# Hybrid transformer layer: modulated norms, windowed attention, state-space branch, gated MLP

A Trainium2 kernel in Tile, and a series of changes to it. Each change is traced through the code, then its result is given.

The kernel runs 1024 rows through one layer in two halves of 512, with each fp32 operand of the large products split into a high and a low part and multiplied by `mm3`. TensorE accumulates in the PSUM tags `mm` and `sm`, four banks each, while ScalarE and VectorE evacuate, activate and normalise. SBUF is a few large tiles (`FR`, `FP`, `FA`, `WV`, then `FB`, later `GR` and `GF`) that `view` cuts by KiB offset; `Ring` hands out fixed slots by call number modulo the slot count, and small vectors come from `M`. The residual rows go to DRAM in `x1_d` and return in the last block of the MLP. Accesses to overlapping bytes are ordered by tracked dependencies in the order of the code, so a slot that is reused keeps only what was written into it last.

## The inputs

The reference program's inputs, by name, type and shape:

~~~text
x: float32 [1, 1024, 1024]
c: float32 [1, 1024]
ada_w: float32 [1, 1024, 6144]
ada_b: float32 [1, 6144]
norm1: float32 [1, 1024]
w_in: float32 [1, 1024, 2312]
conv_w: float32 [1, 4, 1024]
conv_b: float32 [1, 1024]
dt_bias: float32 [1, 8]
A_log: float32 [1, 8]
D_skip: float32 [1, 8]
sinks: float32 [1, 8]
attn_out_norm: float32 [1, 512]
ssm_out_norm: float32 [1, 512]
w_o: float32 [1, 1024, 1024]
norm2: float32 [1, 1024]
w_gate_up: float32 [1, 1024, 5632]
w_down: float32 [1, 2816, 1024]
rel_bias: float32 [32, 8]
final_norm: float32 [1024]
~~~

## The kernel

This version passes the check below.

~~~python
from contextlib import ExitStack
import concourse.bass as bass
import concourse.tile as tile
from concourse import mybir
from concourse._compat import with_exitstack
F32 = mybir.dt.float32
F32R = mybir.dt.float32r
AF = mybir.ActivationFunctionType
ALU = mybir.AluOpType
AX = mybir.AxisListType
PSUM = bass.MemoryType.PSUM
DRAM = bass.MemoryType.DRAM
P = 128
D = 1024
KT = 8
NF = 22
MOD_ROWS = (3, 3, 3, 3, 2, 2, 0, 0)
GATE2 = (2, 0)
WARM = (16, 5)
EPS = 1e-6
NEG = -1e30
C_C, C_ADAB, C_N1, C_N2, C_AON, C_SON, C_CW, C_CB = 0, 8, 56, 64, 72, 76, 80, 112
K_ID, K_TRI, K_STR, K_ONE, K_SEL, K_OH, K_MASK = 0, 128, 256, 384, 512, 524, 908
K_N = 1292
FP_MISC = 1536
FR_N, FP_N, FA_N, FB_N, GR_N, GF_N = 109 * 256 + 128, FP_MISC + 3072, 70 * 256 + 8, 6480, 44 * 256, 50 * 256
FBLOCKS = [list(range(a, b)) for a, b in ((0, 4), (4, 6), (6, 10), (10, 14), (14, 18), (18, 22))]
@with_exitstack
def hymba_layer(ctx: ExitStack, tc: tile.TileContext, x, ada01, ada_rest, w_qk, w_vz, w_xbc,
                w_o, w_gu, w_dn, prm, bc, rel, adab_g, fnorm, cst, out):
    nc = tc.nc
    PS = ctx.enter_context(tc.tile_pool(name="ps", bufs=4, space=PSUM))
    DR = ctx.enter_context(tc.tile_pool(name="dr", bufs=1, space=DRAM))
    p_main = ctx.enter_context(tc.tile_pool(name="p_main", bufs=1))
    FR = p_main.tile([P, FR_N], F32R, name="FR")
    FP = p_main.tile([P, FP_N], F32, name="FP")
    def view(t, kb, shape):
        o, n = int(kb * 256), 1
        for d in shape:
            n *= d
        v = t[:, o:o + n]
        if len(shape) == 2:
            v = v.rearrange("p (a b) -> p a b", a=shape[0])
        elif len(shape) == 3:
            v = v.rearrange("p (a b c) -> p a b c", a=shape[0], b=shape[1])
        return v
    class Ring:
        def __init__(self, slots):
            self.slots, self.i = slots, 0
        def __call__(self, shape):
            t, kb = self.slots[self.i % len(self.slots)]
            self.i += 1
            return view(t, kb, shape)
    def ring_at(t, kb, size, n):
        return Ring([(t, kb + size * i) for i in range(n)])
    def dma(out, in_):
        tc.keep_in_program_order(nc.sync.dma_start(out, in_))
    def mm_bank(name):
        return PS.tile([P, 512], F32, tag="mm", bufs=4, name=name)
    def sm_bank(name):
        return PS.tile([P, 512], F32, tag="sm", bufs=4, name=name)
    def sub(out, a, b):
        nc.vector.tensor_tensor(out=out, in0=a, in1=b, op=ALU.subtract)
    def mul(out, a, b):
        nc.vector.tensor_tensor(out=out, in0=a, in1=b, op=ALU.mult)
    def add(out, a, b):
        nc.vector.tensor_tensor(out=out, in0=a, in1=b, op=ALU.add)
    def split(h, l, raw):
        nc.scalar.copy(h, raw)
        sub(l, raw, h.bitcast(F32))
    def mm3(ps, lh, ll, rh, rl, first, last):
        nc.tensor.matmul(ps, lhsT=lh, rhs=rh, start=first, stop=False)
        nc.tensor.matmul(ps, lhsT=lh, rhs=rl, start=False, stop=False)
        nc.tensor.matmul(ps, lhsT=ll, rhs=rh, start=False, stop=last)
    off = [0]
    def M(n):
        off[0] += n
        assert off[0] <= FP_MISC
        return FP[:, off[0] - n:off[0]]
    rings = {}
    def ring(shape, tag, bufs):
        n = 1
        for d in shape:
            n *= d
        if tag not in rings:
            rings[tag] = [[M(n) for _ in range(bufs)], 0]
        r = rings[tag]
        r[1] += 1
        ap = r[0][(r[1] - 1) % bufs]
        return ap if len(shape) == 1 else ap.rearrange("p (a b) -> p a b", a=shape[0])
    p_f1 = ExitStack()
    FA = p_f1.enter_context(tc.tile_pool(name="p_f1a", bufs=1)).tile([P, FA_N], F32, name="FA")
    p_w = tc.tile_pool(name="p_w", bufs=1)
    WV = p_w.__enter__().tile([P, 5 * 1296], F32R, name="WV")
    raw_ring = ring_at(FP, FP_MISC / 256, 4, 3)
    ws_ring = ring_at(FR, 80, 8, 3)
    xa_t = [view(FA, 4 * t, [D]) for t in range(8)]
    scale_ring = ring_at(FA, 52, 4, 3)
    shift_ring = Ring([(FA, 52), (FA, 10)])
    hf_ring = ring_at(FA, 48, 2, 2)
    gacc_ring = ring_at(FA, 66.03125, 1, 2)
    th_ring = ring_at(FA, 66.03125, 2, 2)
    sq_full = view(FR, 100, [D])
    kc = M(K_OH)
    pt = M(120)
    dma(pt, prm)
    nc.scalar.dma_start(kc, cst[:, 0:K_OH])
    bcb = M(32)
    ident, tri = kc[:, K_ID:K_ID + P], kc[:, K_TRI:K_TRI + P]
    strict, ones = kc[:, K_STR:K_STR + P], kc[:, K_ONE:K_ONE + P]
    mhalf = M(8)
    nc.vector.memset(mhalf, -0.5)
    def rstd_of(ss, n, name, count, eps=EPS):
        r = ring([count], f"rstd{count}", 4)
        nc.vector.tensor_scalar(out=r, in0=ss, scalar1=1.0 / n, scalar2=eps, op0=ALU.mult, op1=ALU.add)
        nc.gpsimd.tensor_tensor(out=r, in0=r, in1=mhalf[:, 0:count], op=ALU.pow)
        return r
    def load_norm_x(t):
        xt = xa_t[t]
        dma(xt, x[t * P:(t + 1) * P, :])
        return xt
    def norm_rows(xt, name):
        ss = ring([1], "ss1", 4)
        nc.scalar.activation(sq_full, xt, AF.Square, accum_out=ss)
        r = rstd_of(ss, D, "r_" + name, 1)
        nc.vector.tensor_scalar(out=xt, in0=xt, scalar1=r, scalar2=None, op0=ALU.mult)
    cond = M(8)
    th8 = M(8)
    nc.scalar.activation(th8, pt[:, C_C:C_C + 8], AF.Tanh, scale=0.5)
    nc.vector.scalar_tensor_tensor(out=cond, in0=th8, scalar=1.0, in1=pt[:, C_C:C_C + 8], op0=ALU.add, op1=ALU.mult)
    nc.vector.tensor_scalar(out=cond, in0=cond, scalar1=0.5, scalar2=None, op0=ALU.mult)
    sel = [kc[:, K_SEL + j:K_SEL + j + 1] for j in range(4)]
    delta = kc[:, K_SEL + 4:K_SEL + 12]
    dtb, dskip, sinkb = bcb[:, 0:8], bcb[:, 16:24], bcb[:, 24:32]
    sh1 = M(8)
    g1 = M(8)
    nb1, nb2 = M(8), M(8)
    for nb, nc_, sec in ((nb1, C_N1, 1), (nb2, C_N2, 4)):
        cb = C_ADAB + 8 * sec
        nc.vector.scalar_tensor_tensor(out=nb, in0=pt[:, cb:cb + 8], scalar=1.0, in1=pt[:, nc_:nc_ + 8], op0=ALU.add, op1=ALU.mult)
    def split_h(h, hf, copy):
        copy(h[:, 0], hf)
        sub(h[:, 1], hf, h[:, 0].bitcast(F32))
    def h_tile(h, xts, kt, g, sh, hf, name, banks, copy, fill=0):
        ps = banks("ps_" + name)
        for i in range(4):
            nc.tensor.transpose(ps[:, i * P:(i + 1) * P], xts[i][:, kt * P:(kt + 1) * P], ident)
            if fill:
                keep_warm(fill)
        if sh is None:
            nc.scalar.activation(hf, ps, AF.Copy, scale=g[:, kt:kt + 1])
        else:
            nc.scalar.activation(hf, ps, AF.Identity, scale=g[:, kt:kt + 1], bias=sh[:, kt:kt + 1])
        split_h(h, hf, copy)
    def wtiles(shape):
        n = 1
        for d in shape:
            n *= d
        raw = raw_ring(shape)
        hl = ws_ring([2, n])
        h, l = hl[:, 0], hl[:, 1]
        if len(shape) == 2:
            h, l = (v.rearrange("p (a b) -> p a b", a=shape[0]) for v in (h, l))
        return raw, h, l
    def load_w(src, shape):
        raw, h, l = wtiles(shape)
        dma(raw, src)
        split(h, l, raw)
        return h, l
    def ada_load(sec, kt, ring_):
        blk = ring_([8, P])
        dma(blk, ada01[sec, kt])
        return blk
    def ada_block(sec, kt, blk, dst, norm_col=0, nb=None):
        a = gacc_ring([2, P])
        for kk in range(8):
            j = kk % 2
            if kk < 2:
                nc.vector.tensor_scalar(out=a[:, j], in0=blk[:, kk], scalar1=cond[:, kk:kk + 1], scalar2=None, op0=ALU.mult)
            else:
                nc.vector.scalar_tensor_tensor(out=a[:, j], in0=blk[:, kk], scalar=cond[:, kk:kk + 1], in1=a[:, j], op0=ALU.mult, op1=ALU.add)
        add(a[:, 0], a[:, 0], a[:, 1])
        ps = mm_bank(f"ps_gv{sec}_{kt}")[:, 0:1]
        nc.tensor.matmul(ps, lhsT=a[:, 0], rhs=ones[:, 0:1], start=True, stop=True)
        k = slice(kt, kt + 1)
        if nb is None:
            add(dst[:, k], ps, pt[:, C_ADAB + 8 * sec + kt:C_ADAB + 8 * sec + kt + 1])
        else:
            nc.vector.tensor_scalar(out=dst[:, k], in0=ps, scalar1=pt[:, norm_col + kt:norm_col + kt + 1], scalar2=nb[:, k], op0=ALU.mult, op1=ALU.add)
    qkw = [view(FR, 80 + 5 * kt, [2, 640]) if kt < 4 else view(WV, 1296 / 256 * (kt - 3), [2, 640]) for kt in range(KT)]
    def scale_load(kt):
        blk = ada_load(1, kt, scale_ring)
        raw = raw_ring([640])
        dma(raw, w_qk[kt])
        return blk, raw
    def scale_step(kt, blk, raw):
        ada_block(1, kt, blk, g1, C_N1, nb1)
        split(qkw[kt][:, 0], qkw[kt][:, 1], raw)
    def qk_banks(half):
        return [sm_bank(f"qk{half}_{f}") for f in range(4)] + [mm_bank(f"qk{half}_4")]
    def qk_mm(acc, h, kt):
        for f in range(5):
            fs = slice(f * P, (f + 1) * P)
            mm3(acc[f], qkw[kt][:, 0, fs], qkw[kt][:, 1, fs], h[:, 0], h[:, 1], kt == 0, kt == KT - 1)
    hts = [[view(FR, 32 * half + 4 * kt, [2, 512]) for kt in range(KT)] for half in range(2)]
    qk = [view(FA, 56.03125, [5, 512]), view(FA, 0, [5, 512])]
    hfa = [view(FA, 32 + 2 * kt, [512]) for kt in range(KT)]
    def h0_tile(kt):
        h_tile(hts[0][kt], xa, kt, g1, None, hfa[kt], f"h0_{kt}", mm_bank, nc.scalar.copy)
    def shift_step(kt):
        ada_block(0, kt, ada_load(0, kt, shift_ring), sh1)
        k = slice(kt, kt + 1)
        nc.scalar.copy(shr[:, kt, 0:1], sh1[:, k])
        sub(shr[:, kt, 1:2], sh1[:, k], shr[:, kt, 0:1].bitcast(F32))
    def h1_tile(kt):
        h_tile(hts[1][kt], xb, kt, g1, sh1, hf_ring([512]), f"h1_{kt}", mm_bank, nc.scalar.copy)
    shr = view(FR, 108, [8, 2])
    warm = mm_bank("warm")
    def keep_warm(n):
        for i in range(n):
            nc.tensor.matmul(warm[:, 0:P], lhsT=ident, rhs=ident, start=True, stop=True)
    blk0 = ada_load(1, 0, scale_ring)
    xa = [load_norm_x(t) for t in range(4)]
    raw0 = raw_ring([640])
    dma(raw0, w_qk[0])
    keep_warm(WARM[0])
    ada_block(1, 0, blk0, g1, C_N1, nb1)
    for t in range(4):
        norm_rows(xa[t], f"xa{t}")
    acc5 = qk_banks(0)
    h_tile(hts[0][0], xa, 0, g1, None, hfa[0], "h0_0", mm_bank, nc.scalar.copy, WARM[1])
    split(qkw[0][:, 0], qkw[0][:, 1], raw0)
    scale_step(1, *scale_load(1))
    nc.scalar.dma_start(bcb, bc.partition_broadcast(P))
    for kt in range(KT):
        if kt == 4:
            xb = [load_norm_x(t) for t in range(4, 8)]
            for t in range(4):
                norm_rows(xb[t], f"xb{t}")
        if kt + 1 < KT:
            h0_tile(kt + 1)
        else:
            h1_tile(0)
        qk_mm(acc5, hts[0][kt], kt)
        if kt + 2 < KT:
            scale_step(kt + 2, *scale_load(kt + 2))
        else:
            shift_step(kt + 2 - KT)
    for f in range(5):
        nc.scalar.copy(qk[0][:, f], acc5[f])
    acc5 = qk_banks(1)
    for kt in range(KT):
        if kt + 1 < KT:
            h1_tile(kt + 1)
        qk_mm(acc5, hts[1][kt], kt)
        if kt + 2 < KT:
            shift_step(kt + 2)
        nc.scalar.activation(hfa[kt], hfa[kt], AF.Identity, bias=sh1[:, kt:kt + 1])
        split_h(hts[0][kt], hfa[kt], nc.scalar.copy)
    nc.vector.tensor_scalar(out=bcb[:, 16:24], in0=bcb[:, 16:24], scalar1=0.5, scalar2=None, op0=ALU.mult)
    aneg = M(8)
    nc.scalar.activation(aneg, bcb[:, 8:16], AF.Exp)
    nc.vector.tensor_scalar(out=aneg, in0=aneg, scalar1=-1.0, scalar2=None, op0=ALU.mult)
    aneg4 = M(32).rearrange("p (r h) -> p r h", r=4)
    for r in range(4):
        nc.vector.tensor_scalar(out=aneg4[:, r], in0=aneg, scalar1=1.0 if r < 2 else -1.0, scalar2=None, op0=ALU.mult)
    for f in range(5):
        nc.scalar.copy(qk[1][:, f], acc5[f])
    qkb = M(8)
    qkr = view(FA, 66.03125, [640])
    pss = [mm_bank(f"ps_qkb{e}") for e in range(2)]
    for kt in range(KT):
        for e in range(2):
            for j in range(2):
                nc.tensor.matmul(pss[e][0:2, 0:320], lhsT=shr[:, kt], rhs=qkw[kt][:, j, 320 * e:320 * e + 320], start=kt == 0 and j == 0, stop=kt == KT - 1 and j == 1)
    for e in range(2):
        nc.scalar.copy(qkr[0:2, 320 * e:320 * e + 320], pss[e][0:2, 0:320])
    ps = sm_bank("ps_qkbt")
    for f in range(5):
        nc.tensor.matmul(ps[:, f:f + 1], lhsT=qkr[0:2, f * P:(f + 1) * P], rhs=ones[0:2, 0:1], start=True, stop=True)
    nc.vector.tensor_copy(qkb[:, 0:5], ps[:, 0:5])
    for f in range(5):
        nc.vector.tensor_scalar(out=qk[0][:, f], in0=qk[0][:, f], scalar1=qkb[:, f:f + 1], scalar2=None, op0=ALU.add)
    wv = []
    for kt in range(KT):
        raw = raw_ring([648])
        dma(raw, w_vz[kt])
        w2 = view(WV, 1296 / 256 * (kt - 3), [2, 648]) if kt >= 3 else view(FR, 64 + 5.0625 * kt, [2, 648])
        h, l = w2[:, 0], w2[:, 1]
        split(h, l, raw)
        wv.append((h, l))
    v_sb = [view(FA, 10 + 0.5 * t, [P]) for t in range(8)]
    gz_ring = ring_at(FA, 32, 2, 2)
    gz_d = [DR.tile([P, 512], F32, tag=f"gzd{t}", name=f"gzd{t}") for t in range(8)]
    dtr = M(64).rearrange("p (a b) -> p a b", a=8)
    def vz_tile(t):
        hb, o = hts[t // 4], (t % 4) * P
        pa, pb = mm_bank(f"vza{t}"), mm_bank(f"vzb{t}")
        for half, ps in ((0, pa), (1, pb)):
            c = slice(324 * half, 324 * half + 324)
            for kt in range(KT):
                hh, hl = hb[kt][:, 0, o:o + P], hb[kt][:, 1, o:o + P]
                mm3(ps[:, 0:324], hh, hl, wv[kt][0][:, c], wv[kt][1][:, c], kt == 0, kt == KT - 1)
        nc.scalar.copy(v_sb[t], pa[:, 0:P])
        gz = gz_ring([512])
        for ps, a, b, o2 in ((pa, 128, 324, 0), (pb, 0, 316, 196)):
            n = b - a
            th = th_ring([512])
            nc.scalar.activation(th[:, 0:n], ps[:, a:b], AF.Tanh, scale=0.5)
            nc.vector.scalar_tensor_tensor(out=gz[:, o2:o2 + n], in0=th[:, 0:n], scalar=1.0, in1=ps[:, a:b], op0=ALU.add, op1=ALU.mult)
        add(dtr[:, t], pb[:, 316:324], dtb)
        nc.scalar.dma_start(gz_d[t], gz)
    def fm_tile(half, h, l, bank, kts=range(KT)):
        for kt in kts:
            mm3(bank, h[:, kt], l[:, kt], hts[half][kt][:, 0], hts[half][kt][:, 1], kt == 0, kt == KT - 1)
    for t in range(4):
        vz_tile(t)
    oh = view(FA, 44, [384])[0:32]
    nc.scalar.dma_start(oh, cst[0:32, K_OH:K_OH + 384])
    mk = view(FA, 45.5, [384])[0:8]
    nc.scalar.dma_start(mk, cst[0:8, K_MASK:K_MASK + 384])
    relt = M(8)[0:32]
    nc.scalar.dma_start(relt, rel)
    ps = sm_bank("ps_rel")
    nc.tensor.matmul(ps[0:8, 0:384], lhsT=relt, rhs=oh, start=True, stop=True)
    grow = view(FA, 52, [384])[0:8]
    nc.vector.scalar_tensor_tensor(out=grow, in0=ps[0:8, 0:384], scalar=8.0, in1=mk, op0=ALU.mult, op1=ALU.add)
    gd = DR.tile([8, 384], F32, tag="gd", name="gd")
    nc.scalar.dma_start(gd, grow)
    gr = DR.tile([P, 3072], F32, tag="gr", name="gr")
    nc.scalar.dma_start(gr, bass.AP(gd.tensor, gd.offset, [[0, P], [1, 3072]]))
    tb = view(FA, 36, [8, 256])
    nc.scalar.dma_start(tb, bass.AP(gr.tensor, gr.offset + 127, [[3071, P], [384, 8], [1, 256]]))
    def ada_row(sec, parts, kks=range(8)):
        n = D // len(parts)
        for kk in kks:
            raw = raw_ring([D])
            dma(raw, ada_rest[sec - 2, kk])
            for i, a in enumerate(parts):
                r = raw[:, n * i:n * i + n]
                if kk == 0:
                    nc.vector.tensor_scalar(out=a, in0=r, scalar1=cond[:, 0:1], scalar2=None, op0=ALU.mult)
                else:
                    nc.vector.scalar_tensor_tensor(out=a, in0=r, scalar=cond[:, kk:kk + 1], in1=a, op0=ALU.mult, op1=ALU.add)
    def gate(sec, g, a):
        for e in range(2):
            ps = sm_bank(f"psg{sec}_{e}")
            nc.tensor.matmul(ps, lhsT=ones, rhs=a[:, 512 * e:512 * e + 512], start=True, stop=True)
            nc.scalar.copy(g[e], ps)
    arow = view(FA, 16, [D])
    gate1 = [view(FA, 14, [512]), view(FA, 48, [512])]
    ada_row(2, [arow])
    brow = raw_ring([D])[0:1]
    dma(brow, adab_g[0:1])
    add(arow[0:1], arow[0:1], brow)
    xw = [load_w(w_xbc[f], [KT, P]) for f in range(3)]
    for t in range(4, 8):
        vz_tile(t)
    gate(2, gate1, arow)
    p_w.__exit__(None, None, None)
    FB = p_f1.enter_context(tc.tile_pool(name="p_f1b", bufs=1)).tile([P, FB_N], F32, name="FB")
    mix = [[view(FR, 64, [2, 4, 512]), view(FR, 0, [2, 4, 512])], [view(FR, 16, [2, 4, 512]), view(FR, 32, [2, 4, 512])]]
    y_ring = ring_at(FA, 44, 2, 1)
    def mix_out(yn, t, part, name):
        m, o = mix[t // 4][part], (t % 4) * P
        ps = sm_bank("psm_" + name)
        for k in range(4):
            nc.tensor.transpose(ps[:, k * P:(k + 1) * P], yn[:, k * P:(k + 1) * P], ident)
        pv = ps.rearrange("p (k t) -> p k t", k=4)
        nc.scalar.copy(m[:, 0, :, o:o + P], pv)
        sub(m[:, 1, :, o:o + P], pv, m[:, 0, :, o:o + P].bitcast(F32))
    def attn(t):
        q, o = qk[t // 4], (t % 4) * P
        nk = 1 if t == 0 else 2
        ko = P if t == 0 else 0
        W = nk * P
        sc = view(FB, 0, [8, 256])
        st = ring([4, 8], "ast", 2)
        negm, ds, es, mx = (st[:, j] for j in range(4))
        for j in range(4):
            ps = sm_bank(f"pss{t}_{j}")
            g = j % 2
            rows = slice(64 * g, 64 * g + 64)
            ks = [(q, 512 // 4 * (t % 4 - nk + 1), W)] if t % 4 >= nk - 1 else [(qk[t // 4 - 1], 384, P), (q, 0, P)]
            for u in range(2):
                c = 256 * u
                for src, k0, n in ks:
                    nc.tensor.matmul(ps[:, c:c + n], lhsT=q[rows, 2 * (j // 2) + u, o:o + P], rhs=src[rows, 4, k0:k0 + n], start=True, stop=True)
                    c += n
            h0 = 4 * g + 2 * (j // 2)
            for h in (h0, h0 + 1):
                nc.vector.tensor_tensor_reduce(out=sc[:, h, ko:256], in0=ps[:, 256 * (h - h0):256 * (h - h0) + W], in1=tb[:, h, ko:256], scale=0.125,
                                               scalar=sinkb[:, h:h + 1], op0=ALU.add, op1=ALU.max, accum_out=mx[:, h:h + 1])
        sub(es, sinkb, mx)
        nc.vector.tensor_scalar(out=negm, in0=mx, scalar1=-1.0, scalar2=None, op0=ALU.mult)
        nc.scalar.activation(es, es, AF.Exp)
        for h in range(8):
            nc.scalar.activation(sc[:, h, ko:256], sc[:, h, ko:256], AF.Exp, bias=negm[:, h:h + 1], accum_out=ds[:, h:h + 1])
        add(ds, ds, es)
        nc.vector.reciprocal(out=ds, in_=ds)
        pT = view(FB, 8, [8, 2, P])
        per = 4 // nk
        for j in range(0, 8, per):
            ps = sm_bank(f"pst{t}_{j}")
            for a in range(per):
                for b in range(nk):
                    c = (a * nk + b) * P
                    nc.tensor.transpose(ps[:, c:c + P], sc[:, j + a, ko + b * P:ko + (b + 1) * P], ident)
            nc.scalar.copy(pT[:, j:j + per, 0:nk], ps.rearrange("p (a b q) -> p a b q", a=per, b=nk))
        py = sm_bank(f"psy{t}")
        for h in range(8):
            g = h // 4
            for b in range(nk):
                tk = t - nk + 1 + b
                nc.tensor.matmul(py[:, h * 64:(h + 1) * 64], lhsT=pT[:, h, b], rhs=v_sb[tk][:, 64 * g:64 * g + 64], start=(b == 0), stop=(b == nk - 1))
        y = y_ring([512])
        mul(y.rearrange("p (h d) -> p h d", h=8), py.rearrange("p (h d) -> p h d", h=8), ds.unsqueeze(2).to_broadcast([P, 8, 64]))
        ss = ring([1], "ss1", 4)
        nc.scalar.activation(view(FB, 14, [512]), y, AF.Square, accum_out=ss)
        r = rstd_of(ss, 512, f"ra{t}", 1)
        nc.scalar.activation(y, y, AF.Copy, scale=r)
        mix_out(y, t, 0, f"a{t}")
    halo = M(24).rearrange("p (a b) -> p a b", a=8)
    nc.vector.memset(halo, 0.0)
    xraw_ring = Ring([(FA, 52), (FA, 54.015625)])
    xbc_sb = [[view(FA, 16 + 2 * f, [512]) for f in range(8)],
              [view(FA, 56.03125 + 2 * f, [512]) for f in range(4)] + [view(FA, 46, [512]), view(FB, 18, [512]), view(FB, 20, [512]), view(FA, 64.03125, [512])]]
    def xbc_tile(half, f):
        h, l = xw[f] if half == 0 and f < len(xw) else load_w(w_xbc[f], [KT, P])
        ps = mm_bank(f"psx{half}_{f}")
        fm_tile(half, h, l, ps)
        rw = xraw_ring([515])
        nc.vector.tensor_copy(rw[:, 0:3], halo[:, f])
        nc.scalar.copy(rw[:, 3:515], ps)
        if half == 0:
            nc.vector.tensor_copy(halo[:, f], rw[:, 512:515])
        y = xbc_sb[half][f]
        cw = lambda k: pt[:, C_CW + 8 * k + f:C_CW + 8 * k + f + 1]
        nc.scalar.activation(y, ps, AF.Identity, scale=cw(3), bias=pt[:, C_CB + f:C_CB + f + 1])
        for k in range(3):
            nc.vector.scalar_tensor_tensor(out=y, in0=rw[:, k:k + 512], scalar=cw(k), in1=y, op0=ALU.mult, op1=ALU.add)
        th = th_ring([512])
        nc.scalar.activation(th, y, AF.Tanh, scale=0.5)
        nc.vector.scalar_tensor_tensor(out=y, in0=th, scalar=1.0, in1=y, op0=ALU.add, op1=ALU.mult)
    state = view(FA, 50, [512])
    def ssd_prep(half):
        x_ = dtr[:, 4 * half:4 * half + 4].rearrange("p a b -> p (a b)")
        w = view(FB, 17, [6, 32])
        e, u, d, iz, ln, dt = (w[:, i] for i in range(6))
        nc.vector.scalar_tensor_tensor(out=e, in0=x_, scalar=-1.0, in1=x_, op0=ALU.mult, op1=ALU.max)
        nc.scalar.activation(e, e, AF.Exp, scale=-1.0)
        nc.vector.tensor_scalar(out=u, in0=e, scalar1=1.0, scalar2=None, op0=ALU.add)
        nc.scalar.activation(ln, u, AF.Ln)
        nc.vector.tensor_scalar(out=d, in0=u, scalar1=-1.0, scalar2=None, op0=ALU.add)
        nc.vector.tensor_scalar(out=iz, in0=d, scalar1=0.0, scalar2=None, op0=ALU.is_equal)
        add(ln, ln, iz)
        add(d, d, iz)
        nc.vector.reciprocal(out=d, in_=d)
        mul(ln, ln, d)
        mul(ln, ln, e)
        nc.vector.scalar_tensor_tensor(out=dt, in0=x_, scalar=0.0, in1=ln, op0=ALU.max, op1=ALU.add)
        s = ring([3, 32], "ssd_s", 2)
        dta, dth, dtd = s[:, 0], s[:, 1], s[:, 2]
        mul(dta.rearrange("p (a b) -> p a b", b=8), dt.rearrange("p (a b) -> p a b", b=8), aneg.unsqueeze(1).to_broadcast([P, 4, 8]))
        nc.vector.tensor_scalar(out=dth, in0=dt, scalar1=0.5, scalar2=None, op0=ALU.mult)
        ps = sm_bank(f"psc{half}")
        for i, m in enumerate((tri, ones, strict)):
            nc.tensor.matmul(ps[:, 32 * i:32 * i + 32], lhsT=m, rhs=dta, start=True, stop=True)
        ex = ring([3, 32], "ssd_e", 2)
        nc.scalar.activation(ex.rearrange("p a b -> p (a b)"), ps[:, 0:96], AF.Exp)
        nc.vector.tensor_scalar(out=ex[:, 0], in0=ex[:, 0], scalar1=0.5, scalar2=None, op0=ALU.mult)
        mul(dtd, dth, ex[:, 2])
        dta4 = view(FB, 16, [4, 32])
        mul(dta4.rearrange("p c (r h) -> p c r h", r=4), dt.rearrange("p (c h) -> p c h", h=8).unsqueeze(2).to_broadcast([P, 4, 4, 8]),
            aneg4.unsqueeze(1).to_broadcast([P, 4, 4, 8]))
        ps = sm_bank(f"pacs{half}")
        nc.tensor.matmul(ps[:, 0:P], lhsT=dta4.rearrange("p c q -> p (c q)"), rhs=tri, start=True, stop=True)
        zh = view(FR, 108, [P])
        nc.scalar.copy(zh, ps[:, 0:P])
        z = view(FB, 16.5, [P])
        nc.vector.tensor_scalar(out=z, in0=ps[:, 0:P], scalar1=sel[1], scalar2=None, op0=ALU.mult)
        nc.vector.scalar_tensor_tensor(out=z, in0=zh.bitcast(F32), scalar=sel[0], in1=z, op0=ALU.mult, op1=ALU.add)
        vt = view(FR, 108.5 + 0.5 * half, [P])
        nc.vector.tensor_scalar(out=vt, in0=z, scalar1=sel[3], scalar2=sel[2], op0=ALU.mult, op1=ALU.add)
        nc.vector.tensor_scalar(out=z, in0=z, scalar1=sel[2], scalar2=sel[3], op0=ALU.mult, op1=ALU.add)
        w2 = view(FR, 104, [8, P])
        mul(w2, z.unsqueeze(1).to_broadcast([P, 8, P]), delta.unsqueeze(2).to_broadcast([P, 8, P]))
        return s, ex, vt, w2
    def hd(ap):
        return ap.rearrange("p (h d) -> p h d", h=8)
    def bch(ap):
        return ap.unsqueeze(2).to_broadcast([P, 8, 64])
    def ssd_chunk(t, prep):
        s, ex, vt, w2 = prep
        half, o = t // 4, (t % 4) * P
        xb_, hs = xbc_sb[half], slice(8 * (t % 4), 8 * (t % 4) + 8)
        rows = slice(32 * (t % 4), 32 * (t % 4) + 32)
        E = view(FB, 0, [8, P])
        for j in range(2):
            ps = sm_bank(f"seg{t}_{j}")
            nc.tensor.matmul(ps, lhsT=vt[rows], rhs=w2[rows, 4 * j:4 * j + 4].rearrange("p h l -> p (h l)"), start=True, stop=True)
            e = E[:, 4 * j:4 * j + 4].rearrange("p h l -> p (h l)")
            nc.scalar.activation(e, ps, AF.Relu, scale=-1.0)
            nc.scalar.activation(e, e, AF.Exp, scale=-1.0)
        ps = sm_bank(f"cb{t}")
        for g in range(2):
            nc.tensor.matmul(ps[:, g * P:(g + 1) * P], lhsT=xb_[4 + g][:, o:o + P], rhs=xb_[6 + g][:, o:o + P], start=True, stop=True)
        for g in range(2):
            nc.tensor.transpose(ps[:, 256 + g * P:256 + (g + 1) * P], xb_[4 + g][:, o:o + P], ident)
        cb = view(FB, 4, [2, P])
        nc.vector.scalar_tensor_tensor(out=cb, in0=ps[:, 0:256].rearrange("p (g l) -> p g l", g=2), scalar=0.25, in1=tri.unsqueeze(1).to_broadcast([P, 2, P]), op0=ALU.mult, op1=ALU.mult)
        bt = view(FB, 5, [2, P])
        nc.scalar.activation(bt.rearrange("p g n -> p (g n)"), ps[:, 256:512], AF.Copy, scale=0.5)
        e4 = E.rearrange("p (g h) l -> p g h l", g=2)
        mul(e4, e4, cb.unsqueeze(2).to_broadcast([P, 2, 4, P]))
        ps = sm_bank(f"xst{t}")
        for f in range(4):
            nc.tensor.transpose(ps[:, f * P:(f + 1) * P], xb_[f][:, o:o + P], ident)
        xs = view(FB, 6, [3, 512])
        nc.scalar.copy(xs[:, 0], ps)
        mul(hd(xs[:, 1]), hd(xs[:, 0]), bch(s[:, 1, hs]))
        mul(hd(xs[:, 2]), hd(xs[:, 0]), bch(s[:, 2, hs]))
        nc.gpsimd.tensor_tensor(out=hd(xs[:, 0]), in0=hd(xs[:, 0]), in1=bch(dskip), op=ALU.mult)
        y = y_ring([512])
        if t > 0:
            ps = sm_bank(f"yoff{t}")
            for g in range(2):
                nc.tensor.matmul(ps[:, 256 * g:256 * g + 256], lhsT=xb_[6 + g][:, o:o + P], rhs=state[:, 256 * g:256 * g + 256], start=True, stop=True)
            mul(hd(y), hd(ps), bch(ex[:, 0, hs]))
            add(y, y, xs[:, 0])
        ps = sm_bank(f"ydg{t}")
        for h in range(8):
            nc.tensor.matmul(ps[:, 64 * h:64 * h + 64], lhsT=E[:, h], rhs=xs[:, 1, 64 * h:64 * h + 64], start=True, stop=True)
        add(y, ps, y if t > 0 else xs[:, 0])
        gz = gz_ring([512])
        nc.scalar.dma_start(gz, gz_d[t])
        mul(y, y, gz)
        if t < 7:
            ps = sm_bank(f"st{t}")
            for g in range(2):
                nc.tensor.matmul(ps[:, 256 * g:256 * g + 256], lhsT=bt[:, g], rhs=xs[:, 2, 256 * g:256 * g + 256], start=True, stop=True)
            if t == 0:
                nc.scalar.copy(state, ps)
            else:
                nc.gpsimd.tensor_tensor(out=hd(state), in0=hd(state), in1=bch(ex[:, 1, hs]), op=ALU.mult)
                add(state, state, ps)
        ss = ring([2], "ss2", 4)
        for g in range(2):
            nc.scalar.activation(view(FB, 12, [256]), y[:, 256 * g:256 * g + 256], AF.Square, accum_out=ss[:, g:g + 1])
        r = rstd_of(ss, 256, f"rs{t}", 2, 4 * EPS)
        for g in range(2):
            nc.scalar.activation(y[:, 256 * g:256 * g + 256], y[:, 256 * g:256 * g + 256], AF.Copy, scale=r[:, g:g + 1])
        mix_out(y, t, 1, f"s{t}")
    sh2, g2 = M(8), M(8)
    def second_mod():
        gv2 = M(16)
        for j in range(4):
            ps = sm_bank(f"ps_gv2{j}")
            for k in range(4):
                nc.tensor.transpose(ps[:, k * P:(k + 1) * P], mod2[j // 2][j % 2][:, k * P:(k + 1) * P], ident)
            nc.vector.reduce_sum(out=gv2[:, 4 * j:4 * j + 4], in_=ps.rearrange("p (a b) -> p a b", a=4), axis=AX.X)
        add(sh2, gv2[:, 0:8], pt[:, C_ADAB + 24:C_ADAB + 32])
        mul(g2, gv2[:, 8:16], pt[:, C_N2:C_N2 + 8])
        add(g2, g2, nb2)
    mod2 = [[view(FB, 18, [512]), view(FB, 20, [512])], [view(FB, 22, [512]), view(FA, 46, [512])]]
    for t in range(4):
        attn(t)
    rows = [(3 + r // 8, r % 8) for r in range(16)]
    for f in range(8):
        xbc_tile(0, f)
        for _ in range(MOD_ROWS[f]):
            sec, kk = rows.pop(0)
            ada_row(sec, [view(FB, 18, [D])] if sec == 3 else mod2[1], [kk])
    second_mod()
    prep = ssd_prep(0)
    for t in range(4):
        ssd_chunk(t, prep)
    for t in range(4, 8):
        attn(t)
    for f in range(8):
        xbc_tile(1, f)
    x1_d = [DR.tile([P, D], F32, tag=f"x1d{t}", name=f"x1d{t}") for t in range(8)]
    h2 = [[view(FR, 64 + 4 * k if k < 4 else 4 * k - 16, [2, 512]) for k in range(8)], [view(FR, 16 + 4 * k, [2, 512]) for k in range(8)]]
    wot_ring = Ring([(FA, 52), (FB, 22)])
    hf_ring = ring_at(FA, 66.03125, 2, 2)
    sq_half = view(FB, 12, [512])
    xn_buf = [view(FA, kb, [D]) for kb in (0, 4, 36, 40)]
    def out_proj(half):
        xr = []
        for t in range(4):
            r = view(FA, 16 + 4 * t, [D])
            dma(r, x[(4 * half + t) * P:(4 * half + t + 1) * P, :])
            xr.append(r)
        ss = [ring([2], "ss_n", 4) for t in range(4)]
        for e in range(2):
            banks = [mm_bank(f"wo{half}{e}{t}") for t in range(4)]
            for u in range(4):
                raw, h, l = wtiles([2, 512])
                dma(raw, w_o[e, u])
                for j in range(2):
                    nw = pt[:, C_AON + 2 * u + j:C_AON + 2 * u + j + 1]
                    nc.scalar.activation(h[:, j], raw[:, j], AF.Copy, scale=nw)
                    nc.vector.scalar_tensor_tensor(out=l[:, j], in0=raw[:, j], scalar=nw, in1=h[:, j].bitcast(F32), op0=ALU.mult, op1=ALU.subtract)
                for t in range(4):
                    m = mix[half][u // 2]
                    for j in range(2):
                        k = (2 * u + j) % 4
                        mm3(banks[t], m[:, 0, k, t * P:(t + 1) * P], m[:, 1, k, t * P:(t + 1) * P], h[:, j], l[:, j], u == 0 and j == 0, u == 3 and j == 1)
            for t in range(4):
                es = slice(512 * e, 512 * e + 512)
                tmp = wot_ring([512])
                mul(tmp, banks[t], gate1[e])
                add(xr[t][:, es], xr[t][:, es], tmp)
                nc.scalar.activation(sq_half, xr[t][:, es], AF.Square, accum_out=ss[t][:, e:e + 1])
        return xr, ss
    def second_norm(half, xr, ss):
        xn = []
        for t in range(4):
            s1 = ring([1], "ss1", 4)
            add(s1, ss[t][:, 0:1], ss[t][:, 1:2])
            r = rstd_of(s1, D, f"r2_{half}{t}", 1)
            n = xn_buf[t]
            for e in range(2):
                es = slice(512 * e, 512 * e + 512)
                nc.vector.tensor_scalar(out=n[:, es], in0=xr[t][:, es], scalar1=r, scalar2=None, op0=ALU.mult)
            dma(x1_d[4 * half + t], xr[t])
            xn.append(n)
        for kt in range(KT):
            h_tile(h2[half][kt], xn, kt, g2, sh2, hf_ring([512]), f"h2{half}_{kt}", sm_bank, nc.vector.tensor_copy)
    act = {}
    def gate_up(f, half):
        pss = []
        for s in range(2):
            if (f, s) not in resident:
                resident[(f, s)] = load_w(w_gu[f + NF * s], [KT, P])
            h, l = resident[(f, s)]
            ps = mm_bank(f"psgu{f}{s}{half}")
            for kt in range(KT):
                t = h2[half][kt]
                mm3(ps, h[:, kt], l[:, kt], t[:, 0], t[:, 1], kt == 0, kt == KT - 1)
            pss.append(ps)
        ah = act_slot(f, half)
        act[f, half] = ah
        sg = rb["sg"]([512])
        nc.scalar.activation(sg, pss[0], AF.Silu)
        mul(sg, sg, pss[1])
        nc.scalar.copy(ah[:, 0], sg)
        sub(ah[:, 1], sg, ah[:, 0].bitcast(F32))
    resident = {}
    wdn = {}
    rb = {"sg": Ring([(FA, 10), (FA, 12)])}
    def act_slot(f, half):
        i = f % 4
        return view(FR, 48 + 4 * i, [2, 512]) if half == 0 else view(GR, 4 * i, [2, 512])
    def load_dn(fs, e, scaled=False):
        for f in fs:
            raw = rb["rawd"]([512])
            dma(raw, w_dn[f * P:(f + 1) * P, 512 * e:512 * e + 512])
            w = rb["wd"]([2, 512])
            if scaled:
                mul(raw, raw, gate2[:, 512 * e:512 * e + 512])
            split(w[:, 0], w[:, 1], raw)
            wdn[f, e] = w
    def down_tile(fs, t, e, name):
        ps = mm_bank(name)
        for i, f in enumerate(fs):
            w = wdn[f, e]
            a, o = act[f, t // 4], (t % 4) * P
            mm3(ps, a[:, 0, o:o + P], a[:, 1, o:o + P], w[:, 0], w[:, 1], i == 0, i == len(fs) - 1)
        return ps
    prep = ssd_prep(1)
    xr, ss = out_proj(0)
    second_norm(0, xr, ss)
    for t in range(4, 8):
        ssd_chunk(t, prep)
    for f in FBLOCKS[0][0:3]:
        gate_up(f, 0)
    xr, ss = out_proj(1)
    for f in FBLOCKS[0][3:4]:
        gate_up(f, 0)
    pre = {(f, s): load_w(w_gu[f + NF * s], [KT, P]) for f, s in ((0, 0), (0, 1), (1, 0))}
    second_norm(1, xr, ss)
    p_f1.close()
    p_g = ctx.enter_context(tc.tile_pool(name="p_g", bufs=1))
    GR = p_g.tile([P, GR_N], F32R, name="GR")
    GF = p_g.tile([P, GF_N], F32, name="GF")
    rb["sg"] = ring_at(GF, 38, 2, 2)
    rb["rawd"] = ring_at(GF, 32, 2, 3)
    rb["wd"] = Ring([(FR, 104)] + [(GR, 16 + 4 * i) for i in range(7)])
    yacc = [view(GF, 4 * t, [D]) for t in range(8)]
    resident = {}
    resident.update(pre)
    for f in FBLOCKS[0]:
        gate_up(f, 1)
    gate2 = None
    for b, fs in enumerate(FBLOCKS):
        if b > 0:
            for f in fs:
                gate_up(f, 0)
                gate_up(f, 1)
        if b < len(FBLOCKS) - 1:
            for e in range(2):
                load_dn(fs, e)
                if (b, e) == GATE2:
                    grow2, gate2 = view(GF, 46, [D]), view(GF, 42, [D])
                    dma(gate2[0:1], adab_g[1:2])
                for t in range(8):
                    ps = down_tile(fs, t, e, f"dn{b}{e}{t}")
                    es = slice(512 * e, 512 * e + 512)
                    if b == 0:
                        nc.scalar.copy(yacc[t][:, es], ps)
                    else:
                        add(yacc[t][:, es], yacc[t][:, es], ps)
                    if (b, e) == GATE2:
                        ada_row(5, [grow2], [t])
                if (b, e) == GATE2:
                    add(grow2[0:1], grow2[0:1], gate2[0:1])
                    gate(5, [gate2[:, 0:512], gate2[:, 512:1024]], grow2)
        else:
            fnb = grow2
            dma(fnb, fnorm.partition_broadcast(P))
            for t in range(8):
                x1 = raw_ring([D])
                dma(x1, x1_d[t])
                mul(yacc[t], yacc[t], gate2)
                add(yacc[t], yacc[t], x1)
            load_dn(fs, 0, True)
            load_dn(fs, 1, True)
            for t in range(8):
                ss = ring([2], "ss2", 4)
                for e in range(2):
                    ps = down_tile(fs, t, e, f"dn{b}{e}{t}")
                    es = slice(512 * e, 512 * e + 512)
                    ya = yacc[t][:, es]
                    add(ya, ya, ps)
                    nc.scalar.activation(rb["sg"]([512]), ya, AF.Square, accum_out=ss[:, e:e + 1])
                s1 = ring([1], "ss1", 4)
                add(s1, ss[:, 0:1], ss[:, 1:2])
                r = rstd_of(s1, D, f"rf{t}", 1)
                nc.vector.scalar_tensor_tensor(out=yacc[t], in0=yacc[t], scalar=r, in1=fnb, op0=ALU.mult, op1=ALU.mult)
                dma(out[t * P:(t + 1) * P, :], yacc[t])
def _constants():
    import numpy as np
    k = np.zeros((P, K_N), np.float32)
    i = np.arange(P)
    k[:, K_ID:K_ID + P] = np.eye(P)
    k[:, K_TRI:K_TRI + P] = i[:, None] <= i[None, :]
    k[:, K_STR:K_STR + P] = i[:, None] > i[None, :]
    k[:, K_ONE:K_ONE + P] = 1.0
    r = (i // 8) % 4
    k[:, K_SEL] = np.where(r % 2 == 0, 1.0, -1.0)
    k[:, K_SEL + 1] = r % 2
    k[:, K_SEL + 2] = r < 2
    k[:, K_SEL + 3] = r >= 2
    k[:, K_SEL + 4:K_SEL + 12] = (i % 8)[:, None] == np.arange(8)[None, :]
    dist = 255 - np.arange(384)
    n = np.maximum(dist, 0)
    large = 16 + (np.log(np.maximum(n, 1) / 16) / np.log(128 / 16) * 16).astype(np.int32)
    bucket = np.where(n < 16, n, np.minimum(large, 31)).astype(np.int32)
    ok = (dist >= 0) & (dist < 128)
    k[0:32, K_OH:K_OH + 384] = (np.arange(32)[:, None] == bucket[None, :]) & ok[None, :]
    k[0:8, K_MASK:K_MASK + 384] = np.where(ok, 0.0, NEG)[None, :]
    return k
def _layout(inputs):
    import numpy as np
    a = {k: np.asarray(v) for k, v in inputs.items()}
    o = {}
    o["x"] = a["x"].reshape(1024, D)
    ada = a["ada_w"][0].reshape(8, P, 6, 8, P)
    o["ada01"] = ada[:, :, 0:2].transpose(2, 3, 1, 0, 4)
    o["ada_rest"] = a["ada_w"][0].reshape(8, P, 6, D)[:, :, 2:].transpose(2, 0, 1, 3)
    w = a["w_in"][0]
    q = w[:, 0:512].reshape(D, 2, 4, 64).transpose(0, 2, 1, 3).reshape(D, 512)
    o["w_qk"] = np.concatenate([q, w[:, 512:640]], 1).reshape(8, P, 640)
    o["w_vz"] = np.concatenate([w[:, 640:1280], w[:, 2304:2312]], 1).reshape(8, P, 648)
    o["w_xbc"] = w[:, 1280:2304].reshape(8, P, 8, P).transpose(2, 1, 0, 3)
    o["w_o"] = a["w_o"][0].reshape(4, 2, P, 2, 512).transpose(3, 0, 2, 1, 4)
    o["w_gu"] = a["w_gate_up"][0].reshape(8, P, 44, P).transpose(2, 1, 0, 3)
    o["w_dn"] = a["w_down"][0]
    o["prm"] = np.concatenate([a[k].reshape(-1, P) for k in
                               ("c", "ada_b", "norm1", "norm2", "attn_out_norm", "ssm_out_norm", "conv_w", "conv_b")], 0).T
    o["bc"] = np.concatenate([a[k].reshape(-1) for k in ("dt_bias", "A_log", "D_skip", "sinks")])
    o["rel"] = a["rel_bias"]
    o["adab_g"] = a["ada_b"].reshape(6, D)[[2, 5]]
    o["fnorm"] = a["final_norm"]
    o["cst"] = _constants()
    return {k: np.ascontiguousarray(v) for k, v in o.items()}
def kernel(**inputs):
    import concourse.bacc as bacc
    from concourse.bass_utils import run_bass_kernel_spmd
    arrays = _layout(inputs)
    nc = bacc.Bacc("TRN2", target_bir_lowering=False, num_devices=1, dynamic_dma_scratch_size=1024)
    args = [nc.dram_tensor(f"in_{k}", v.shape, mybir.dt.from_np(v.dtype), kind="ExternalInput").ap() for k, v in arrays.items()]
    args.append(nc.dram_tensor("out", (1024, D), F32, kind="ExternalOutput").ap())
    with tile.TileContext(nc) as tc:
        hymba_layer(tc, *args)
    r = run_bass_kernel_spmd(nc, [{f"in_{k}": v for k, v in arrays.items()}], core_ids=[0])
    return r.results[0]["out"].reshape(1, 1024, D)
~~~

## The check

Each version is built for the chip and then run in the instruction-level simulator with its race detector on. The run must end, and the outputs must be finite and agree with the reference within bounds. A version can fail by a data race (a PSUM bank conflict among them), a semaphore race, a deadlock, NaN or inf, wrong values, a read of memory that it has not written, or a refusal by the build. The simulator fills memory that was never written with NaN and refuses most reads of bytes that still belong to an earlier tile. Tile gives a tile its slot at its first write; tiles of one tag take their slots in the order in which the code first writes them, while other ready work may be reordered; a deadlock over slots is found when the kernel is built.

## Change 1, to the kernel above

~~~diff
--- before.py
+++ after.py
@@ -349,9 +349,9 @@
             nc.scalar.copy(g[e], ps)
     arow = view(FA, 16, [D])
     gate1 = [view(FA, 14, [512]), view(FA, 48, [512])]
-    ada_row(2, [arow])
     brow = raw_ring([D])[0:1]
     dma(brow, adab_g[0:1])
+    ada_row(2, [arow])
     add(arow[0:1], arow[0:1], brow)
     xw = [load_w(w_xbc[f], [KT, P]) for f in range(3)]
     for t in range(4, 8):
@@ -436,8 +436,8 @@
             nc.vector.tensor_copy(halo[:, f], rw[:, 512:515])
         y = xbc_sb[half][f]
         cw = lambda k: pt[:, C_CW + 8 * k + f:C_CW + 8 * k + f + 1]
-        nc.scalar.activation(y, ps, AF.Identity, scale=cw(3), bias=pt[:, C_CB + f:C_CB + f + 1])
-        for k in range(3):
+        nc.vector.tensor_scalar(out=y, in0=rw[:, 0:512], scalar1=cw(0), scalar2=pt[:, C_CB + f:C_CB + f + 1], op0=ALU.mult, op1=ALU.add)
+        for k in range(1, 4):
             nc.vector.scalar_tensor_tensor(out=y, in0=rw[:, k:k + 512], scalar=cw(k), in1=y, op0=ALU.mult, op1=ALU.add)
         th = th_ring([512])
         nc.scalar.activation(th, y, AF.Tanh, scale=0.5)
@@ -547,9 +547,9 @@
         ss = ring([2], "ss2", 4)
         for g in range(2):
             nc.scalar.activation(view(FB, 12, [256]), y[:, 256 * g:256 * g + 256], AF.Square, accum_out=ss[:, g:g + 1])
-        r = rstd_of(ss, 256, f"rs{t}", 2, 4 * EPS)
+        r = rstd_of(ss, 4 * 256, f"rs{t}", 2)
         for g in range(2):
-            nc.scalar.activation(y[:, 256 * g:256 * g + 256], y[:, 256 * g:256 * g + 256], AF.Copy, scale=r[:, g:g + 1])
+            nc.vector.tensor_scalar(out=y[:, 256 * g:256 * g + 256], in0=y[:, 256 * g:256 * g + 256], scalar1=r[:, g:g + 1], scalar2=0.5, op0=ALU.mult, op1=ALU.mult)
         mix_out(y, t, 1, f"s{t}")
     sh2, g2 = M(8), M(8)
     def second_mod():
@@ -583,15 +583,13 @@
     h2 = [[view(FR, 64 + 4 * k if k < 4 else 4 * k - 16, [2, 512]) for k in range(8)], [view(FR, 16 + 4 * k, [2, 512]) for k in range(8)]]
     wot_ring = Ring([(FA, 52), (FB, 22)])
     hf_ring = ring_at(FA, 66.03125, 2, 2)
-    sq_half = view(FB, 12, [512])
-    xn_buf = [view(FA, kb, [D]) for kb in (0, 4, 36, 40)]
+    sq_full = view(FB, 12, [D])
     def out_proj(half):
         xr = []
         for t in range(4):
             r = view(FA, 16 + 4 * t, [D])
             dma(r, x[(4 * half + t) * P:(4 * half + t + 1) * P, :])
             xr.append(r)
-        ss = [ring([2], "ss_n", 4) for t in range(4)]
         for e in range(2):
             banks = [mm_bank(f"wo{half}{e}{t}") for t in range(4)]
             for u in range(4):
@@ -611,19 +609,17 @@
                 tmp = wot_ring([512])
                 mul(tmp, banks[t], gate1[e])
                 add(xr[t][:, es], xr[t][:, es], tmp)
-                nc.scalar.activation(sq_half, xr[t][:, es], AF.Square, accum_out=ss[t][:, e:e + 1])
-        return xr, ss
-    def second_norm(half, xr, ss):
+        return xr
+    def second_norm(half, xr):
+        for t in range(4):
+            dma(x1_d[4 * half + t], xr[t])
         xn = []
         for t in range(4):
-            s1 = ring([1], "ss1", 4)
-            add(s1, ss[t][:, 0:1], ss[t][:, 1:2])
-            r = rstd_of(s1, D, f"r2_{half}{t}", 1)
-            n = xn_buf[t]
-            for e in range(2):
-                es = slice(512 * e, 512 * e + 512)
-                nc.vector.tensor_scalar(out=n[:, es], in0=xr[t][:, es], scalar1=r, scalar2=None, op0=ALU.mult)
-            dma(x1_d[4 * half + t], xr[t])
+            ss = ring([1], "ss1", 4)
+            nc.scalar.activation(sq_full, xr[t], AF.Square, accum_out=ss)
+            r = rstd_of(ss, D, f"r2_{half}{t}", 1)
+            n = xr[t]
+            nc.vector.tensor_scalar(out=n, in0=xr[t], scalar1=r, scalar2=None, op0=ALU.mult)
             xn.append(n)
         for kt in range(KT):
             h_tile(h2[half][kt], xn, kt, g2, sh2, hf_ring([512]), f"h2{half}_{kt}", sm_bank, nc.vector.tensor_copy)
@@ -648,7 +644,7 @@
         sub(ah[:, 1], sg, ah[:, 0].bitcast(F32))
     resident = {}
     wdn = {}
-    rb = {"sg": Ring([(FA, 10), (FA, 12)])}
+    rb = {"sg": Ring([(FA, 36), (FA, 38)])}
     def act_slot(f, half):
         i = f % 4
         return view(FR, 48 + 4 * i, [2, 512]) if half == 0 else view(GR, 4 * i, [2, 512])
@@ -669,17 +665,17 @@
             mm3(ps, a[:, 0, o:o + P], a[:, 1, o:o + P], w[:, 0], w[:, 1], i == 0, i == len(fs) - 1)
         return ps
     prep = ssd_prep(1)
-    xr, ss = out_proj(0)
-    second_norm(0, xr, ss)
+    xr = out_proj(0)
+    second_norm(0, xr)
     for t in range(4, 8):
         ssd_chunk(t, prep)
-    for f in FBLOCKS[0][0:3]:
+    for f in FBLOCKS[0][0:2]:
         gate_up(f, 0)
-    xr, ss = out_proj(1)
-    for f in FBLOCKS[0][3:4]:
+    xr = out_proj(1)
+    for f in FBLOCKS[0][2:4]:
         gate_up(f, 0)
     pre = {(f, s): load_w(w_gu[f + NF * s], [KT, P]) for f, s in ((0, 0), (0, 1), (1, 0))}
-    second_norm(1, xr, ss)
+    second_norm(1, xr)
     p_f1.close()
     p_g = ctx.enter_context(tc.tile_pool(name="p_g", bufs=1))
     GR = p_g.tile([P, GR_N], F32R, name="GR")
@@ -687,6 +683,7 @@
     rb["sg"] = ring_at(GF, 38, 2, 2)
     rb["rawd"] = ring_at(GF, 32, 2, 3)
     rb["wd"] = Ring([(FR, 104)] + [(GR, 16 + 4 * i) for i in range(7)])
+    x1_ring = raw_ring
     yacc = [view(GF, 4 * t, [D]) for t in range(8)]
     resident = {}
     resident.update(pre)
@@ -720,7 +717,7 @@
             fnb = grow2
             dma(fnb, fnorm.partition_broadcast(P))
             for t in range(8):
-                x1 = raw_ring([D])
+                x1 = x1_ring([D])
                 dma(x1, x1_d[t])
                 mul(yacc[t], yacc[t], gate2)
                 add(yacc[t], yacc[t], x1)
~~~

The change loads `brow` before `ada_row(2, [arow])`, computes the convolution's first tap on VectorE, moves the gated-norm factor of one half, and makes `second_norm` store and then normalise `xr` in place. Two things are to be checked: whether `brow` still holds the `adab_g` row when `add` reads it, and whether `x1_d` receives `xr` before `second_norm` scales it.

`raw_ring` is `ring_at(FP, FP_MISC / 256, 4, 3)`: three slots of 1024 fp32 columns, handed out by call number modulo 3. The `w_qk` loads make eight calls and the `w_vz` loads eight more, numbers 0 to 15, so `brow` takes call 16, slot 1. `ada_row(2, [arow])` then makes calls 17 to 24; `kk` 2 is call 19 and `kk` 5 is call 22, both slot 1. These overlapping accesses keep the order of the code, so `add(arow[0:1], arow[0:1], brow)` reads partition 0 of `ada_rest[0, 5]` where the `adab_g` row had been.

`second_norm` emits `dma(x1_d[4 * half + t], xr[t])` for all four tiles before the `tensor_scalar` that writes `n = xr[t]`. That write covers bytes the DMA reads and is held until the DMA is complete, so `x1_d` gets the unscaled rows.

The wrong row reaches `gate(2, gate1, arow)`, whose matmul with `ones` adds partition 0 into every row of `gate1`. `out_proj` multiplies both halves by `gate1`, so every output row carries a wrong gate bias.

Verdict: it gives wrong values.

Result: the version gave wrong values.

~~~text
output 0 (1, 1024, 1024): relative error 1.065e-01 (under 2e-2 is asked for); farthest at (0, 25, 543): 96.86788177490234 for 319.7923583984375
~~~

## Change 2, to the kernel above

~~~diff
--- before.py
+++ after.py
@@ -583,15 +583,13 @@
     h2 = [[view(FR, 64 + 4 * k if k < 4 else 4 * k - 16, [2, 512]) for k in range(8)], [view(FR, 16 + 4 * k, [2, 512]) for k in range(8)]]
     wot_ring = Ring([(FA, 52), (FB, 22)])
     hf_ring = ring_at(FA, 66.03125, 2, 2)
-    sq_half = view(FB, 12, [512])
-    xn_buf = [view(FA, kb, [D]) for kb in (0, 4, 36, 40)]
+    sq_full = view(FB, 12, [D])
     def out_proj(half):
         xr = []
         for t in range(4):
             r = view(FA, 16 + 4 * t, [D])
             dma(r, x[(4 * half + t) * P:(4 * half + t + 1) * P, :])
             xr.append(r)
-        ss = [ring([2], "ss_n", 4) for t in range(4)]
         for e in range(2):
             banks = [mm_bank(f"wo{half}{e}{t}") for t in range(4)]
             for u in range(4):
@@ -611,19 +609,17 @@
                 tmp = wot_ring([512])
                 mul(tmp, banks[t], gate1[e])
                 add(xr[t][:, es], xr[t][:, es], tmp)
-                nc.scalar.activation(sq_half, xr[t][:, es], AF.Square, accum_out=ss[t][:, e:e + 1])
-        return xr, ss
-    def second_norm(half, xr, ss):
+        return xr
+    def second_norm(half, xr):
+        for t in range(4):
+            dma(x1_d[4 * half + t], xr[t])
         xn = []
         for t in range(4):
-            s1 = ring([1], "ss1", 4)
-            add(s1, ss[t][:, 0:1], ss[t][:, 1:2])
-            r = rstd_of(s1, D, f"r2_{half}{t}", 1)
-            n = xn_buf[t]
-            for e in range(2):
-                es = slice(512 * e, 512 * e + 512)
-                nc.vector.tensor_scalar(out=n[:, es], in0=xr[t][:, es], scalar1=r, scalar2=None, op0=ALU.mult)
-            dma(x1_d[4 * half + t], xr[t])
+            ss = ring([1], "ss1", 4)
+            nc.scalar.activation(sq_full, xr[t], AF.Square, accum_out=ss)
+            r = rstd_of(ss, D, f"r2_{half}{t}", 1)
+            n = xr[t]
+            nc.vector.tensor_scalar(out=n, in0=xr[t], scalar1=r, scalar2=None, op0=ALU.mult)
             xn.append(n)
         for kt in range(KT):
             h_tile(h2[half][kt], xn, kt, g2, sh2, hf_ring([512]), f"h2{half}_{kt}", sm_bank, nc.vector.tensor_copy)
@@ -648,7 +644,7 @@
         sub(ah[:, 1], sg, ah[:, 0].bitcast(F32))
     resident = {}
     wdn = {}
-    rb = {"sg": Ring([(FA, 10), (FA, 12)])}
+    rb = {"sg": Ring([(FA, 36), (FA, 38)])}
     def act_slot(f, half):
         i = f % 4
         return view(FR, 48 + 4 * i, [2, 512]) if half == 0 else view(GR, 4 * i, [2, 512])
@@ -669,17 +665,17 @@
             mm3(ps, a[:, 0, o:o + P], a[:, 1, o:o + P], w[:, 0], w[:, 1], i == 0, i == len(fs) - 1)
         return ps
     prep = ssd_prep(1)
-    xr, ss = out_proj(0)
-    second_norm(0, xr, ss)
+    xr = out_proj(0)
+    second_norm(0, xr)
     for t in range(4, 8):
         ssd_chunk(t, prep)
-    for f in FBLOCKS[0][0:3]:
+    for f in FBLOCKS[0][0:2]:
         gate_up(f, 0)
-    xr, ss = out_proj(1)
-    for f in FBLOCKS[0][3:4]:
+    xr = out_proj(1)
+    for f in FBLOCKS[0][2:4]:
         gate_up(f, 0)
     pre = {(f, s): load_w(w_gu[f + NF * s], [KT, P]) for f, s in ((0, 0), (0, 1), (1, 0))}
-    second_norm(1, xr, ss)
+    second_norm(1, xr)
     p_f1.close()
     p_g = ctx.enter_context(tc.tile_pool(name="p_g", bufs=1))
     GR = p_g.tile([P, GR_N], F32R, name="GR")
@@ -687,6 +683,7 @@
     rb["sg"] = ring_at(GF, 38, 2, 2)
     rb["rawd"] = ring_at(GF, 32, 2, 3)
     rb["wd"] = Ring([(FR, 104)] + [(GR, 16 + 4 * i) for i in range(7)])
+    x1_ring = raw_ring
     yacc = [view(GF, 4 * t, [D]) for t in range(8)]
     resident = {}
     resident.update(pre)
@@ -720,7 +717,7 @@
             fnb = grow2
             dma(fnb, fnorm.partition_broadcast(P))
             for t in range(8):
-                x1 = raw_ring([D])
+                x1 = x1_ring([D])
                 dma(x1, x1_d[t])
                 mul(yacc[t], yacc[t], gate2)
                 add(yacc[t], yacc[t], x1)
~~~

The change removes `xn_buf` and the split sum of squares, has `second_norm` store `xr` to `x1_d` and normalise it in place, moves the first `sg` ring, and shifts one `gate_up` after `out_proj(1)`. Two things are to be checked: whether `x1_d` receives the values of `xr` from before scaling, and whether `sq_full` and the `sg` slots cover no bytes still to be read.

`out_proj` finishes its `add` into `xr[t]`; `second_norm` then emits `dma(x1_d[4 * half + t], xr[t])` for all four tiles, and only afterwards the `tensor_scalar` that writes `n = xr[t]`. That write overlaps the DMA's source, so it waits for the DMA's completion semaphore. The Trainium skill, in "DMA: Bandwidth & Descriptors", says that the full count of 16 means all data landed. `x1_d` therefore holds the unscaled rows.

`sq_full` is FB 12 to 16 KiB. Those bytes held `pT` (8 to 16) and the squares scratch at 14, last used in `attn(7)`, and the scratch at 12 in `ssd_chunk`, which is never read back. `dta4` begins at 16. `norm_rows` ran while the name still meant `view(FR, 100, [D])`.

The `sg` slots are FA 36 to 40, inside `tb` (36 to 44), whose last reader is `attn(7)`, before `xbc_tile(1, f)` and every `gate_up`. Around them lie `gz_ring` at 32 to 36, `y_ring` at 44 to 46 and `xr` at 16 to 32. Slices `[0:2]` and `[2:4]` still cover the four entries of `FBLOCKS[0]` once.

Verdict: it passes the check.

Result: the version passed the check.

## Change 3, on top of change 2

~~~diff
--- before.py
+++ after.py
@@ -583,7 +583,8 @@
     h2 = [[view(FR, 64 + 4 * k if k < 4 else 4 * k - 16, [2, 512]) for k in range(8)], [view(FR, 16 + 4 * k, [2, 512]) for k in range(8)]]
     wot_ring = Ring([(FA, 52), (FB, 22)])
     hf_ring = ring_at(FA, 66.03125, 2, 2)
-    sq_full = view(FB, 12, [D])
+    sq_half = view(FB, 12, [512])
+    xn_buf = [view(FA, kb, [D]) for kb in (0, 4, 36, 40)]
     def out_proj(half):
         xr = []
         for t in range(4):
~~~

The change replaces the definition of `sq_full` at `view(FB, 12, [D])` with definitions of `sq_half` and `xn_buf`, leaving `second_norm` as it was. Two things are to be checked: whether the buffer that `sq_full` names inside `second_norm` holds no data still to be read when the squares are written, and whether the `xn_buf` views leave the `sg` slots in `FA` undisturbed.

With its second definition gone, `sq_full` in `second_norm` is the early `view(FR, 100, [D])`, FR 100 to 104 KiB. `ws_ring` is `ring_at(FR, 80, 8, 3)`, so its slot 2 is 96 to 104, with `h` in the first 4 KiB and `l` in 100 to 104. Its calls are three for `xw`, five and eight in `xbc_tile`, eight in `out_proj(0)`, four in `gate_up`, eight in `out_proj(1)` and four in `gate_up`: 0 to 39. The loads of `pre` are 40, 41 and 42, so `(0, 1)` sits in slot 2.

`second_norm(1, xr)` follows and writes squares into FR 100 to 104 four times. `gate_up(0, 1)` afterwards takes `resident[(0, 1)]` from `pre`, and `mm3` multiplies an `l` that holds the squares of `xr[3]`.

`view` only slices `FA`, and `second_norm` sets `n = xr[t]`, so the `xn_buf` views write nothing over the `sg` slots at FA 36 to 40.

The up projection of `f` 0 is thus wrong for rows 512 to 1023, and `down_tile` carries it into the output.

Verdict: it gives wrong values.

Result: the version gave wrong values.

~~~text
output 0 (1, 1024, 1024): relative error 9.981e-01 (under 2e-2 is asked for); farthest at (0, 718, 326): 1599.83154296875 for -1242.0584716796875
~~~
